# A change to a kernel

A Trainium2 kernel in raw Bass. Each change is traced through the code before it is run; then its result is given, and at the end why.

## The inputs

From the reference program:

~~~python
D_MODEL = 1024
BATCH = 1
SEQ = 512
DEPTH = 1
N_MEM = 256
EPS = 1e-6
GLA_HEADS = 4
GLA_DK = D_MODEL // (2 * GLA_HEADS)
GLA_DV = D_MODEL // GLA_HEADS
GLA_RANK = 16
GLA_GATE_NORM = 16.0
GLA_CHUNK = 64
DSA_HEADS = 8
DSA_KV_HEADS = 2
DSA_HD = D_MODEL // DSA_HEADS
IDX_HEADS = 8
IDX_DIM = 64
TOPK_MAX = 256
Q_BLOCK = 128
REL_BUCKETS = 32
REL_MAX_DIST = 128
X_HEADS = 4
X_HD = D_MODEL // X_HEADS
N_BRANCH = 3
SPLIT_SIZES = (
    GLA_HEADS * GLA_DK,
    GLA_HEADS * GLA_DK,
    GLA_HEADS * GLA_DV,
    GLA_RANK,
    GLA_HEADS * GLA_DV,
    DSA_HEADS * DSA_HD,
    DSA_KV_HEADS * DSA_HD,
    DSA_KV_HEADS * DSA_HD,
    IDX_HEADS * IDX_DIM,
    IDX_DIM,
    IDX_HEADS,
    DSA_HEADS * DSA_HD,
    X_HEADS * X_HD,
    X_HEADS * X_HD,
    N_BRANCH * D_MODEL,
)
W_IN_COLS = 11352
DEPTH_2 = 2
N_A_LAYERS = DEPTH_2 // 2
N_B_LAYERS = DEPTH_2 - N_A_LAYERS
HEAD_DIM = 64
ROPE_THETA = 10000.0
MLSTM_HEADS = 4
MLSTM_DQK = MLSTM_DV // 2
MLSTM_CHUNK = 64
def setup_inputs(seed=0):
    out = dict(first_inputs(seed))
    for name, value in second_inputs(seed + 1).items():
        if name != "x":
            out[name + "_2"] = value
    return out
def setup_inputs(seed=0):
    import zlib
    import numpy as np
    out = dict(_drawn_inputs(seed))
    spreads = {}
    factors = {'g_mem': 5.444,
     'g_mem_2': 3.64,
     'sinks_b_2': 27.334,
     'b_gla_a': 3.147,
     'g_gla': 2.872,
     'g_mlstm_out_2': 3.06,
     'g_kv_2': 8.0}
    for name, (base, spread) in spreads.items():
        noise = np.random.default_rng([zlib.crc32(name.encode()), seed]).standard_normal(out[name].shape)
        drawn = base * np.exp(spread * noise) if base else spread * noise
        out[name] = __import__('jax').numpy.asarray(drawn.astype(out[name].dtype))
    for name, factor in factors.items():
        out[name] = (out[name] * factor).astype(out[name].dtype)
    return out
~~~

## The kernel

This version passes the check below. Parts that the changes do not touch are left out, as marked.

~~~python
import math
from contextlib import ExitStack
import numpy as np
import concourse.bass as bass
from concourse import mybir
F32 = mybir.dt.float32
F32R = mybir.dt.float32r
I32 = mybir.dt.int32
U32 = mybir.dt.uint32
ALU = mybir.AluOpType
ACT = mybir.ActivationFunctionType
AX = mybir.AxisListType
P = 128
# ... lines 14 to 52 left out
def swa_columns():
    order = []
    for block in range(SW_H // 2):
        for half in range(2):
            order.append(6 * (block // 3) + 3 * half + block % 3)
    return order
SWA_ORDER = swa_columns()
def swa_blocks(half):
    return [(t, b) for t in (2 * half, 2 * half + 1) for b in range(0 if t else 1, 2)]
# ... lines 62 to 97 left out
            run("w_in_a", 768, 768)
            full("w_in_a", 2312)
            run("w_in_a", 1536, 768)
        else:
            full("w_kv", 0)
            for c in range(3):
                out.append([("w_in_b", 0, KT, 64 * SWA_ORDER[4 * c + i], 64, 64 * i) for i in range(4)])
                if c == 1:
                    full("w_kv", 256)
            full("w_in_b", 768)
            run("w_mem_kv_1", 0, 2 * C)
        run(f"w_out_{layer}", 0, 1024)
        for c in range(FF // C):
            full(f"w_ffn_in_{layer}", C * c)
            full(f"w_ffn_in_{layer}", FF + C * c)
        for c in range(4):
            for r0, rt in FFN_ROWS:
                full(f"w_ffn_out_{layer}", C * c, r0=r0, rt=rt)
    return out
NS = len(slots())
def first_slot(weight):
    return next(s for s, pieces in enumerate(slots()) if pieces[0][0] == weight)
def slot_width(s):
    return {0: P, first_slot("w_in_a"): GATES}.get(s, C)
PAIRS = FF // C
FIRST, LAST = 2, 2 * PAIRS - 1
PRODUCTS = ([(name, i) for i in range(FIRST, LAST + 1) for name in ("P1", "P2", "P5", "P6", "P4-", "P3-", "P7")]
            + [("P4", LAST), ("P3", LAST)])
DONE = {}
for _name, _i in PRODUCTS:
    if not _name.endswith("-") or _i > FIRST:
# ... lines 129 to 146 stand in the diff
          "act_first": PAIRS - 1, "act_second": PAIRS - 1, "act_hi": PAIRS, "act_lo": PAIRS, "half_hi": 1}
def whole(s):
    return s // 2 - SEVEN // 2 * sum(s >= first_slot(f"w_ffn_in_{layer}") + 2 * PAIRS for layer in range(2))
def value_pieces(c):
    out = []
    for h in range(ML_H):
        a, b = max(C * c, ML_DV * h), min(C * (c + 1), ML_DV * (h + 1))
        if a < b:
            out.append((h, a - ML_DV * h, b - ML_DV * h, a - C * c))
    return out
class Waits:
    def __init__(self, eng, chain):
        self.eng, self.chain, self.at, self.links = eng, chain, {}, 0
    def next(self, sem, by=1):
        self.at[sem.name] = self.at.get(sem.name, 0) + by
        self.eng.wait_ge(sem, self.at[sem.name])
    def link(self, instruction):
        self.links += 1
        instruction.then_inc(self.chain, 1)
        self.eng.wait_ge(self.chain, self.links)
def build(nc, stream, x_in, mem_in, mem2_in, consts, cols, gposts, wup, gmlb, pos_in, line, out):
    ctx = ExitStack()
    with ctx:
        def sb(name, shape, dt=F32):
            return ctx.enter_context(nc.sbuf_tensor(name, shape, dt))
        def region(name, kbytes):
            base = ctx.enter_context(ExitStack())
            def place(tensor, at, shape, dt=F32):
                with ExitStack() as inner:
                    if at:
                        inner.enter_context(nc.sbuf_tensor(f"before_{tensor}", [P, int(at * 256)], F32))
                    return inner.enter_context(nc.sbuf_tensor(tensor, shape, dt))
# ... lines 179 to 181 left out
        raw = sb("raw", [P, 2, KT, C])
# ... lines 183 to 188 left out
        place, close = region("H", 32)
# ... lines 190 to 202 left out
        place, close = region("XR", 16)
# ... lines 204 to 212 left out
        place, close = region("R", 99)
# ... lines 214 to 271 left out
        mo0 = place("mo0", 60, [P, 2, T])
        xpm = place("xpm", 32, [P, 2, NT, M])
        xptm = place("xptm", 40, [P, 2, 2, T])
        yahi = place("yahi", 16, [P, KT, T], F32R)
        yalo = place("yalo", 0, [P, KT, T], F32R)
        ljunk = place("ljunk", 16, [P, ML_DV])
        mk0 = place("mk0", 80, [P, 2, M])
        mv0 = place("mv0", 82, [P, 2, M])
        bhi = place("bhi", 0, [P, KT, T], F32R)
        blo = place("blo", 16, [P, KT, T], F32R)
        sk = place("sk", 32, [P, NT, C])
        sv = place("sv", 36, [P, NT, C])
        sq = place("sq", 40, [P, 3, NT, C])
        qrT = place("qrT", 40, [P, 6, T])
        mqb = place("mqb", 52, [P, 2, T])
        ra = place("ra", 56, [P, NT, C])
        rb = place("rb", 89, [P, NT, C])
        slg0 = place("slg0", 93, [P, 2, 2, C])
        memxb = place("memxb", 70, [P, 2, D])
        memjb = place("memjb", 62, [P, 1, D])
        slg_first = place("slg_first", 66, [P, 2, 2, C])
        so = place("so", 62, [P, 6, T])
        skr = place("skr", 81, [P, NT, C])
        krT = place("krT", 85, [P, 2, T])
        sqra = place("sqra", 32, [P, NT, C])
        xpt1 = [place("xpt1a", 32, [P, 2, T]), place("xpt1b", 81, [P, 2, T])]
        cs = place("cs", 97, [P, 2, NT, 32])
        a32 = place("a32", 0, [P, FFT, T])
        alo = place("alo", 0, [P, FFT, T], F32R)
        ahi = place("ahi", 44, [P, FFT, T], F32R)
        left32 = place("left32", 8, [P, 4, 4, C])
# ... lines 303 to 309 stand in the diff
        hi_places, lo_places = (b_[:, :, :, :].rearrange("p s k c -> p (s k c)").rearrange("p (o k c) -> p o k c", o=8, k=4)
                                for b_ in (whi, wlo))
        def operand_place(name, i, a):
# ... lines 313 to 323 stand in the diff
        gate_act = gated_[:, 0:4, C:T]
        def corner(i, at_):
            if i % 2 == 0:
                return gate_act[:, at_, :]
            return a32[:, i - 1 + at_ // 2, at_ % 2 * C:at_ % 2 * C + C]
        def act_corners(q):
            return a32[:, 2 * q:2 * q + 2, :].rearrange("p j (h t) -> p (j h) t", h=2)
        low = slice(IDX_D, BIAS_ROW + 1)
        ident = K[:, K_ID:K_ID + P]
        u64 = K[:, K_U64:K_U64 + P]
        u128 = K[:, K_U128:K_U128 + P]
        ones = K[:, K_ONE:K_ONE + P]
        swa = K[:, K_SWA:K_SWA + C]
        dcm = K[:, K_DCM:K_DCM + P]
        lcm = K[:, K_LCM:K_LCM + P]
        hot = K[0:BUCKETS, K_HOT:K_HOT + 384]
        inv = K[:, K_INV:K_INV + 32]
        relb_v = V[0:BUCKETS, V_ALL:V_COLS]
        epsv = V[:, V_EPS:V_EPS + 1]
        ss = small[:, 0:16]
        root = small[:, 16:32]
        rstd = small[:, 32:48]
        iwt = small[:, 48:80].rearrange("p (t h) -> p t h", t=NT)
        nmax = small[:, 80:88].rearrange("p (b t) -> p b t", b=2)
        psum_ = small[:, 340:348].rearrange("p (b t) -> p b t", b=2)
        prec = small[:, 360:368].rearrange("p (b t) -> p b t", b=2)
        top8 = small[:, 96:104]
        dec = small[:, 104:136].rearrange("p (h c) -> p h c", h=GLA_H)
        lgt = small[:, 136:168].rearrange("p (t g) -> p t g", t=NT)
        lex = small[:, 184:200].rearrange("p (t h) -> p t h", t=NT)
        lgf = small[:, 200:216].rearrange("p (t h) -> p t h", t=NT)
# ... lines 355 to 375 left out
        S = {}
# ... lines 377 to 397 left out
        for name in COUNTS:
            sem(name)
        def reached(eng, layer):
            def wait(name, count):
                eng.wait_ge(S[name], COUNTS[name] * layer + count)
# ... lines 403 to 405 left out
        def _(pe):
# ... lines 407 to 417 left out
            def gemm_features(hi, lo, groups=(0, P), rows=P, tokens=T, arrival=None, between=None, beside=None):
# ... lines 419 to 421 left out
                for g, c in enumerate(groups):
                    for i, k in enumerate(row_order(m) if arrival is normed else range(KT)):
# ... lines 424 to 433 left out
            def gemm_tokens(hi, lo, width=C, tiles=NT, arrival=None, between=None, beside=None):
# ... lines 435 to 441 left out
                for t in range(tiles):
# ... lines 443 to 445 left out
                    for i, k in enumerate(row_order(m) if arrival is normed_twice else range(KT)):
# ... lines 447 to 470 left out
            def project(hi, lo, first, arrival, parts=(range(4), range(4, KT)), between=None):
                nonlocal n
                for c in range(3):
# ... lines 474 to 480 left out
                    for ks in parts if c == 0 else (range(KT),):
                        if begun == 4 and between:
                            between()
                        for t in range(NT):
                            for i, k in enumerate(ks):
# ... lines 486 to 504 left out
            def turn_normed(src, ready, first=1):
                stored()
                tiles = src.shape[1]
                for t in range(tiles):
                    halved = t == NT - 1
                    w.next(S["xn_half"] if halved else ready)
                    for i, k in enumerate(row_order(m)):
# ... lines 512 to 523 left out
            def cross_head(h, query):
# ... lines 525 to 541 left out
                def values():
                    w.next(S["pt_ready"])
                    for v in range(2):
                        for j in range(2):
                            last = nc.tensor.matmul(PS[:, 6 + v, :], mv[:, j, h * X_HD + v * P:h * X_HD + v * P + P],
                                                    xpt[:, h % 2, j, :], start=(j == 0), stop=(j == 1))
                    last.then_inc(S["pv_psum"], 1)
                return logits, turn, values
            def index_scores(qt, half):
                for h in range(4 * half, 4 * half + 4):
                    if qt > 1 or half:
# ... lines 553 to 695 left out
            def values(u):
                kv, qt = u // NT // 2, u % NT
                w.next(S["pt_ready"])
                if u == 0:
                    pe.wait_ge(pair_free[value_slot % 2], value_slot // 2 + 1)
                for i in range(2):
                    for b in range(qt + 1):
                        last = nc.tensor.matmul(PS[:, 6, i * P:i * P + P], dv[:, b, kv * P:kv * P + P], pt[:, i, b, :],
                                                start=(b == 0), stop=(b == qt))
                last.then_inc(S["pv_psum"], 1)
            def units(first):
                def at(g, late):
                    u = first + g
                    if late:
                        values(u)
# ... lines 711 to 765 left out
            def feed_forward(layer):
# ... lines 767 to 772 left out
                n0, a, free_a, free_b = n, n % 2, m // 2 + 1, (m + 1) // 2 + 1
                bank_a, bank_b = 2 * (m % 2), 2 * ((m + 1) % 2)
                for up in range(2):
# ... lines 776 to 781 left out
                    for j in range(2):
                        for at_, k in enumerate(order):
# ... lines 784 to 793 left out
                def product(i, left, right, bank, begins, ends):
                    o = operand_place(right, i, a)
                    reach("operand_lo", MADE[right, i])
                    for k in range(4):
                        lw, ll = hi_places[:, o, k, :], lo_places[:, o, k, :]
                        rh, rl = (half[:, k, :] for half in left)
# ... lines 800 to 802 left out
                    last.then_inc(S["product_done"], 1)
# ... lines 804 to 811 left out
                def first_block(i):
# ... lines 813 to 816 left out
                    product(i, block(0, 0), "B11", x1(i), True, False)
                def second_block(i):
# ... lines 819 to 822 left out
                    product(i, block(1, 0), "B21", 4, True, True)
                def fifth(i):
# ... lines 825 to 830 left out
                    product(i, left_sum(1), "T1", x3(i), True, False)
                def sixth(i):
# ... lines 833 to 835 left out
                    product(i, left_sum(2), "T2", x1(i), False, False)
                def fourth(i):
                    reach("u3_copied", i - FIRST + 1)
                    product(i, block(1, 1), "T4", x1(i), False, True)
                def third(i):
# ... lines 841 to 843 left out
                    product(i, left_sum(4), "B22", x3(i), False, True)
                def seventh(i):
# ... lines 846 to 848 left out
                    product(i, left_sum(3), "T3", x1(i), False, False)
                for i in range(FIRST, LAST + 1):
# ... lines 851 to 858 left out
                n = n0 + 2 * PAIRS
                def end():
                    fourth(LAST)
                    third(LAST)
# ... lines 863 to 936 left out
            def beside_second_keys(g, late):
# ... lines 938 to 940 left out
                elif (g, late) == (0, 1):
# ... lines 942 to 956 left out
            def heads_step(h, step):
# ... lines 958 to 961 left out
                elif step == 1:
                    w.next(S["lb_ready"])
                    scores(0)
                elif step == 3 and h:
                    w.next(S["hm_ready"])
                    scores(h)
            def beside_first_gate(t):
# ... lines 969 to 973 left out
                elif t == 3:
                    w.next(S["mp_exp"])
                    head_logits(1)
            def beside_second_gate(t):
# ... lines 978 to 980 left out
                elif t == 1:
                    w.next(S["mp_exp"])
                    head_logits(2)
                elif t == 2:
# ... lines 985 to 990 left out
            def beside_third_gate(t):
# ... lines 992 to 994 left out
                elif t == 1:
                    w.next(S["mo_copied"])
                    head_turn(2)
                elif t == 2:
# ... lines 999 to 1018 left out
            def turned_split(k):
                if k == 2:
                    w.next(S["y_lo"], 2)
                elif k in (4, 5, 6):
# ... lines 1023 to 1045 left out
            def logits(u):
                pair_, half = u // 2, u % 2
                if u:
                    w.next(S["lg_ready"])
                for t in (2 * half, 2 * half + 1):
# ... lines 1051 to 1056 left out
            def turn(u):
# ... lines 1058 to 1060 left out
                for i in range(2):
                    for j, (t, b) in enumerate(swa_blocks(u % 2)):
                        last = nc.tensor.transpose(PS[:, 6 + i, j * P:j * P + P], slg[u][:, i, t % 2, b * P:b * P + P], ident)
                last.then_inc(S["p_turned"], 1)
            def values(u):
                w.next(S["pt_ready"])
                if u == 0:
                    pe.wait_ge(pair_free[value_slot % 2], value_slot // 2 + 1)
                for j, (t, b) in enumerate(swa_blocks(u % 2)):
                    for i in range(2):
                        h = SWA_ORDER[2 * (u // 2) + i]
                        ro, kv = slice(SW_HD * (h % 2), SW_HD * (h % 2) + SW_HD), h // 3
                        last = nc.tensor.matmul(PS[ro, 6, (t % 2) * P:(t % 2) * P + P], sv[:, t + b - 1, kv * SW_HD:(kv + 1) * SW_HD],
                                                spt[:, i, j, :], start=(b == 0 or t == 0), stop=(b == 1))
                last.then_inc(S["pv_psum"], 1)
# ... lines 1076 to 1102 left out
            def beside_second_queries(site):
                if site == 5:
                    turn_rotated(sqra)
                elif site == 7:
                    w.next(S["rot_copied"], 2)
                    logits(0)
            def beside_values(site):
                if site == 1:
                    logits(1)
                elif site == 6:
                    turn(0)
            def beside_third_queries(site):
                if site == 0:
                    logits(2)
                elif site == 1:
                    values(0)
                    turn_rotated(skr)
                elif site == 2:
# ... lines 1121 to 1124 left out
                elif site == 3:
                    values(1)
                elif site == 4:
                    logits(4)
                    turn(2)
                elif site == 5:
                    w.next(S["hlo_ready"], 4)
                    turn_memory_half(4)
                    values(2)
                elif site == 7:
                    turn(3)
                    logits(5)
            def beside_memory_queries(site):
                if site == 0:
                    values(3)
                elif site == 1:
                    turn(4)
                elif site == 2:
                    logits(6)
                    values(4)
                    turn_rotated(sqra)
                elif site == 3:
                    logits(7)
                    turn(5)
                elif site == 5:
                    values(5)
                    w.next(S["rot_copied"], 2)
                    logits(8)
                elif site == 6:
                    turn(6)
            def beside_memory_keys(site):
                if site == 0:
                    values(6)
                    logits(9)
                elif site == 2:
                    turn(7)
                elif site == 6:
                    values(7)
                elif site == 7:
                    logits(10)
            def beside_memory_values(site):
                if site == 0:
                    turn(8)
                elif site == 2:
                    values(8)
# ... lines 1170 to 1182 left out
            values(9)
# ... lines 1184 to 1186 left out
            values(10)
# ... lines 1188 to 1195 left out
            values(11)
# ... lines 1197 to 1207 left out
        def _(act):
            w = Waits(act, S["act_chain"])
            n = m = 0
            def copy(out_, in_, scale=1.0, func=ACT.Copy):
                return nc.scalar.activation(out_, in_, func, scale=scale)
            def split(s):
                if s < NS:
# ... lines 1215 to 1218 left out
                    copy(whi[:, s % 2, :, cols_], raw[:, s % 2, :, cols_])\
# ... lines 1220 to 1350 left out
            def index_relu(qt, half):
                for h in range(4 * half, 4 * half + 4):
                    if qt > 1 or half:
# ... lines 1354 to 1449 left out
            for u in range(4 * NT):
# ... lines 1451 to 1453 left out
                elif u in (2, 6, 10):
                    store_features(dq, (u + 2) // 4, DSA_HD ** -0.5, splits=False)
                elif u % 2 == 0:
# ... lines 1457 to 1473 left out
            for h in range(X_H):
                if h + 1 < X_H:
                    store_features(xq, h + 1, X_HD ** -0.5)
                else:
                    z_store()
                cross_turned(h)
                if h + 1 < X_H:
                    cross_exps(h + 1)
                cross_output(h)
            w.next(S["o_copied"], X_H)
            output_upper(xo, 0)
            for c in range(1, 4):
                z_store()
                output_upper(xo, c)
            merge(last=True)
            project(junk1, 4, lambda: memory_roots(memxa, memja, 2))
            def feed_forward(gain, layer, more=True):
                nonlocal n, m
                reach = reached(act, layer)
                n0, a, free_b = n, n % 2, (m + 1) // 2 + 1
                bank_a, bank_b = 2 * (m % 2), 2 * ((m + 1) % 2)
                upper(gain, hhi)
                split(n + 1)
                act.wait_ge(S["hlo_ready"], LOWER[layer])
                for k in range(4, KT):
                    last = copy(h32[:, k, :], PS[:, k, :], V[:, gain + k:gain + k + 1])
                last.then_inc(S["left_kept"], 1)
                computed()
                copy(a32[:, 0:2, :], pair(), func=ACT.Silu).then_inc(pair_free[m % 2], 1)
                n, m = n + 2, m + 2
# ... lines 1504 to 1528 stand in the diff
                operand("T3", FIRST)
                def copy_p1(i):
                    reach("product_done", DONE["P1", i])
                    if i > FIRST:
                        reach("c11_added", i - FIRST)
                    copy(p1_copy, PS[:, bank_a + i % 2, 0:C]).then_inc(S["p1_copied"], 1)
                def copy_u2(i):
                    reach("product_done", DONE["P6", i])
                    if i >= FIRST + 2:
                        reach("c12_added", i - 1 - FIRST)
                    copy(u2_copy[i % 2], PS[:, bank_a + i % 2, 0:C]).then_inc(S["u2_copied"], 1)
                def copy_u3(i):
                    reach("product_done", DONE["P7", i])
                    if i > FIRST:
                        reach("c22_added", i - FIRST)
                    copy(u3_copy, PS[:, bank_a + i % 2, 0:C]).then_inc(S["u3_copied"], 1)
                def take_c21(i):
                    q = i // 2
                    reach("product_done", DONE["P4", i])
                    if i % 2 == 0 and q > 1:
                        reach("act_second", q - 1)
                    copy(corner(i, 1), PS[:, bank_a + i % 2, 0:C], func=ACT.Copy if i % 2 else ACT.Silu)\
                        .then_inc(S["c21_taken"], 1)
                def silu_first(i):
                    reach("c11_added", i - FIRST + 1)
                    reach("c22_added", i - FIRST + 1)
                    copy(gate_act[:, 0::3, :], gate_act[:, 0::3, :], func=ACT.Silu).then_inc(S["silu_first"], 1)
                def silu_second(i):
                    reach("c12_added", i - FIRST + 1)
                    copy(gate_act[:, 2, :], gate_act[:, 2, :], func=ACT.Silu).then_inc(S["silu_second"], 1)
                def upper_act(q):
                    if q:
                        reach("act_first", q)
                        reach("act_second", q)
                    else:
                        act.wait_ge(pair_free[bank_b // 2], free_b)
                    copy(ahi[:, 2 * q:2 * q + 2, :], a32[:, 2 * q:2 * q + 2, :]).then_inc(S["act_hi"], 1)
                def out_split(s, product_):
                    rows = FFT - 2 * KT if s == n0 + 2 * PAIRS else KT
                    act.wait_ge(raw_ready[s % 2], 16 * (s // 2 + 1))
                    reach("product_done", DONE[product_])
                    if rows == KT:
                        copy(whi[:, s % 2, 0:4], raw[:, s % 2, 0:4]).then_inc(S["half_hi"], 1)
                        copy(whi[:, s % 2, 4:KT], raw[:, s % 2, 4:KT]).then_inc(hi_ready[s % 2], 1)
                    else:
                        copy(whi[:, s % 2, 0:rows], raw[:, s % 2, 0:rows]).then_inc(hi_ready[s % 2], 1)
                for i in range(FIRST, LAST + 1):
# ... lines 1576 to 1591 stand in the diff
                        take_c21(i - 1)
                    operand("T4", i)
                    if more_slots:
                        operand("B22", i + 1)
                    if gate_before:
                        silu_second(i - 1)
                    copy_u3(i)
                    if more_slots:
                        operand("T3", i + 1)
                    if i in (6, 10, 14):
                        upper_act((i - 6) // 4)
                n = n0 + 2 * PAIRS
                for q in range(3, 7):
                    upper_act(q)
                take_c21(LAST)
                out_split(n + 1, ("P3", LAST))
                for q in range(7, PAIRS):
                    upper_act(q)
                root_table()
                for c in range(4):
                    for r0, rows in FFN_ROWS:
                        if c == 3 and r0 + rows == FFT:
                            break
                        computed()
                        if r0 + rows == FFT:
                            o_squares(c, PS[:, 4 * ((c + 1) % 2):4 * ((c + 1) % 2) + 4, 0:C], junk2)
                        if c < 3 or r0 == 0:
                            split(n + 2)
                        n += 1
                last_slot(0, junk2, o_ffn, more)
            def store_keys(j):
# ... lines 1623 to 1708 left out
            for before, ks in ((0, row_order(m)[:1]), (1, row_order(m)[1:])):
                split_before = w.at[S["norm_turned"].name] + before
                upper(V_KV, hhi, ks)
                for i, k in enumerate(ks):
# ... lines 1713 to 1732 left out
            def exps(u):
                w.next(S["lg_ready"])
                pair_, half = u // 2, u % 2
                for i in range(2):
                    h = SWA_ORDER[2 * pair_ + i]
                    for t in range(2):
                        j, l_ = 2 * i + t, slg[u][:, i, t, 0 if half or t else P:C]
                        nc.scalar.activation(l_, l_, ACT.Exp, bias=nmax[:, half, j:j + 1], scale=-1.0,
                                             accum_out=psum_[:, half, j:j + 1])
                    last = nc.scalar.activation(esink[:, half, 2 * i:2 * i + 2], nmax[:, half, 2 * i:2 * i + 2], ACT.Exp,
# ... lines 1743 to 1845 left out
        def _(dve):
# ... lines 1847 to 1849 left out
            def split(s):
                if s < NS:
                    dve.wait_ge(hi_ready[s % 2], whole(s) + 1)
                    cols_ = slice(0, slot_width(s))
                    V_.tensor_tensor(wlo[:, s % 2, :, cols_], raw[:, s % 2, :, cols_], whi[:, s % 2, :, cols_], ALU.subtract)\
# ... lines 1855 to 1869 left out
            def norm_last_rows(dst):
# ... lines 1871 to 1873 left out
                for half, signal in ((slice(0, D // 2), "xn_half"), (slice(D // 2, D), "xn_ready")):
                    V_.tensor_scalar(dst[:, t, half], X[:, t, half], rstd[:, at_:at_ + 1], None, ALU.mult).then_inc(S[signal], 1)
# ... lines 1876 to 1878 left out
            def lower(gain, hi, lo, ks=None):
                for k in ks or row_order(m):
                    w.next(S["hhi_ready"])
                    V_.scalar_tensor_tensor(lo[:, k, :], PS[:, k, 0:hi.shape[2]], V[:, gain + k:gain + k + 1],
                                            hi[:, k, :], ALU.mult, ALU.subtract).then_inc(S["hlo_ready"], 1)
            def take_output(o, c, banks, free):
                for half in (slice(0, 2), slice(2, 4)):
                    w.next(S["o_sq"], 2)
                    last = V_.tensor_tensor(o[:, half, c * C:(c + 1) * C], banks[:, half],
                                            gpost[:, c * C:(c + 1) * C].unsqueeze(1).broadcast_to([P, 2, C]), ALU.mult)
                last.then_inc(free, 1)
            def last_slot(o, normed, bank, more):
# ... lines 1891 to 1903 left out
                if quarter:
                    s = n + 1
                    dve.wait_ge(hi_ready[s % 2], whole(s) + 1)
                    V_.tensor_tensor(wlo[:, s % 2, 0:2], raw[:, s % 2, 0:2], whi[:, s % 2, 0:2], ALU.subtract)
# ... lines 1908 to 1912 left out
                elif quarter:
                    V_.tensor_tensor(wlo[:, n % 2, 2:4], raw[:, n % 2, 2:4], whi[:, n % 2, 2:4], ALU.subtract).then_inc(S["lo_half"], 1)
# ... lines 1915 to 1927 left out
            def output_part(src, c, hi, lo_):
                w.next(S["y_hi"])
                V_.tensor_tensor(lo_, src[:, 2 * c:2 * c + 2, :], hi, ALU.subtract).then_inc(S["y_lo"], 1)
# ... lines 1931 to 1939 left out
            def merge(branch, beside=None, ahead=None):
                nonlocal n, m
                for c in range(4):
# ... lines 1943 to 1958 left out
                    if branch == 2:
                        w.next(S["y_hi"])
                        V_.tensor_tensor(dlo[:, 2 * c:2 * c + 2, :], mc, dhi[:, 2 * c:2 * c + 2, :], ALU.subtract)\
                            .then_inc(S["y_lo"], 1)
            def scale(u, p, count, sink=False):
                w.next(S["p_exp"])
                sums, r = psum_[:, u % 2, 0:count], prec[:, u % 2, 0:count]
                if sink:
                    w.link(V_.tensor_tensor(r, sums, esink[:, u % 2, :], ALU.add))
                    sums = r
                w.link(V_.reciprocal(r, sums))
# ... lines 1970 to 1973 left out
            def lower_memory(gain, hi, lo):
                for k in range(KT):
                    w.next(S["hhi_ready"])
                    V_.scalar_tensor_tensor(lo[:, k, :], PS[:, 4 + k % 4, k // 4 * C:k // 4 * C + C], V[:, gain + k:gain + k + 1],
                                            hi[:, k, :], ALU.mult, ALU.subtract).then_inc(S["hlo_ready"], 1)
# ... lines 1979 to 1982 left out
            def index_sum(qt, half):
                score = seen(qt)
                for h in range(4 * half, 4 * half + 4):
# ... lines 1986 to 2015 left out
            V_.scalar_tensor_tensor(la[:, :, :], PS[:, 4:8, :], 0.0, lscr[:, :, :], ALU.min, ALU.subtract)\
# ... lines 2017 to 2149 left out
            w.next(S["o_copied"], X_H)
            z_products(xo)
            merge(2)
            def feed_forward(gain, loads, layer, more=True):
                nonlocal n, m
                reach = reached(dve, layer)
                n0, a = n, n % 2
                bank_a, bank_b = 2 * (m % 2), 2 * ((m + 1) % 2)
                lower(gain, hhi, hlo)
                split(n + 1)
                a11, a12, a21, a22 = (h32[:, 4 * k:4 * k + 4, t * C:t * C + C] for t, k in ((0, 0), (0, 1), (1, 0), (1, 1)))
                s1, s2, s3, s4 = (left32[:, j] for j in range(4))
                reach("left_again", 2)
                reach("left_kept", 1)
                V_.tensor_tensor(s1, a21, a22, ALU.add).then_inc(S["left_sum"], 1)
                V_.tensor_tensor(s3, a11, a21, ALU.subtract).then_inc(S["left_sum"], 1)
                reach("left_sum", 1)
                V_.tensor_tensor(s2, s1, a11, ALU.subtract).then_inc(S["left_sum"], 1)
                reach("left_sum", 3)
                V_.tensor_tensor(s4, a12, s2, ALU.subtract).then_inc(S["left_sum"], 1)
                def late_sum(name, i):
                    s = n0 + i
                    dve.wait_ge(raw_ready[s % 2], 16 * (s // 2 + 1))
                    before = i - 2 if name == "T4" else i - 1
                    if before >= FIRST:
                        reach("operand_lo", MADE[name, before])
                    if name == "T4":
                        reach("sum_made", SUMS["T2", i])
                        reach("late_sum", SUMS["T3", i])
                    b12, b21, b22 = quarter(s, 0, 1), quarter(s, 1, 0), quarter(s, 1, 1)
# ... lines 2180 to 2199 stand in the diff
                V_.tensor_tensor(a32[:, 0:2, :], PS[:, bank_b:bank_b + 2, :], a32[:, 0:2, :], ALU.mult)\
                    .then_inc(pair_free[bank_b // 2], 1)
                n, m = n + 2, m + 2
                left(4, 4)
                operand("B22", FIRST)
                late_sum("T3", FIRST)
                late_sum("T4", FIRST)
                operand("T3", FIRST)
                def add_c11(i):
                    if i > FIRST and i % 2 == 0:
                        reach("act_first", i // 2 - 1)
                    reach("product_done", DONE["P2", i])
                    reach("p1_copied", i - FIRST + 1)
                    V_.tensor_tensor(corner(i, 0), PS[:, 4, 0:C], p1_copy, ALU.add).then_inc(S["c11_added"], 1)
                def add_c22(i):
                    if i > FIRST and i % 2 == 0:
                        reach("act_first", i // 2 - 1)
                    reach("product_done", DONE["P5", i])
                    reach("u3_copied", i - FIRST + 1)
                    V_.tensor_tensor(corner(i, 3), PS[:, bank_b + i % 2, 0:C], u3_copy, ALU.add).then_inc(S["c22_added"], 1)
                def add_c12(i):
                    if i > FIRST and i % 2 == 0:
                        reach("act_second", i // 2 - 1)
                    reach("product_done", DONE["P3", i])
                    reach("u2_copied", i - FIRST + 1)
                    V_.tensor_tensor(corner(i, 2), PS[:, bank_b + i % 2, 0:C], u2_copy[i % 2], ALU.add).then_inc(S["c12_added"], 1)
                def act_first(i):
                    q = i // 2
                    reach("silu_first", q)
                    reach("c11_added", i - FIRST + 1)
                    reach("c22_added", i - FIRST + 1)
                    V_.tensor_tensor(act_corners(q)[:, 0::3, :], act_corners(q)[:, 0::3, :], gate_act[:, 0::3, :], ALU.mult)\
                        .then_inc(S["act_first"], 1)
                def act_second(i):
                    q = i // 2
                    reach("silu_second", q)
                    reach("c21_taken", i - FIRST + 1)
                    reach("c12_added", i - FIRST + 1)
                    V_.tensor_tensor(act_corners(q)[:, 1:3, :], act_corners(q)[:, 1:3, :], gate_act[:, 1:3, :], ALU.mult)\
                        .then_inc(S["act_second"], 1)
                def lower_act(q):
                    reach("act_hi", q + 1)
                    V_.tensor_tensor(alo[:, 2 * q:2 * q + 2, :], a32[:, 2 * q:2 * q + 2, :], ahi[:, 2 * q:2 * q + 2, :], ALU.subtract)\
                        .then_inc(S["act_lo"], 1)
                def out_split(s):
                    rows = FFT - 2 * KT if s == n0 + 2 * PAIRS else KT
                    first = 0
                    if rows == KT:
                        reach("half_hi", 1)
                        V_.tensor_tensor(wlo[:, s % 2, 0:4], raw[:, s % 2, 0:4], whi[:, s % 2, 0:4], ALU.subtract)
                        first = 4
                    dve.wait_ge(hi_ready[s % 2], whole(s) + 1)
                    V_.tensor_tensor(wlo[:, s % 2, first:rows], raw[:, s % 2, first:rows], whi[:, s % 2, first:rows], ALU.subtract)\
                        .then_inc(lo_ready[s % 2], 1)
                for i in range(FIRST, LAST + 1):
                    more_slots = i < LAST
                    up_before = i > FIRST and i % 2 == 0
                    if i > FIRST:
# ... lines 2258 to 2270 stand in the diff
                        out_split(n0 + 2 * PAIRS)
                    operand("T4", i)
                    if i > FIRST:
                        add_c12(i - 1)
                    if up_before:
                        act_second(i - 1)
                    if more_slots:
                        operand("B22", i + 1)
                        operand("T3", i + 1)
                    if i in (6, 10, 14):
                        lower_act((i - 6) // 4)
                n = n0 + 2 * PAIRS
                add_c22(LAST)
                for q in range(3, 7):
                    lower_act(q)
                act_first(LAST)
                add_c12(LAST)
                out_split(n + 1)
                act_second(LAST)
                for q in range(7, PAIRS):
                    lower_act(q)
                dve.wait_ge(S["gpost_loaded"], 16 * loads)
                for c in range(4):
                    for r0, rows in FFN_ROWS:
                        if c == 3 and r0 + rows == FFT:
                            break
                        if r0 + rows == FFT:
                            take_output(o_ffn, c, PS[:, 4 * ((c + 1) % 2):4 * ((c + 1) % 2) + 4, 0:C], S["ffo_free"])
                        if c < 3 or r0 == 0:
                            split(n + 2)
# ... lines 2301 to 2344 left out
            def lower_heads(c, b):
                for i in range(2):
                    k = 2 * c + i
                    w.next(S["y_hi"])
                    V_.scalar_tensor_tensor(yalo[:, k, :], PS[:, b + i, :], gml[:, k:k + 1], yahi[:, k, :],
                                            ALU.mult, ALU.subtract).then_inc(S["y_lo"], 1)
# ... lines 2351 to 2357 left out
            V_.scalar_tensor_tensor(lgf, lgt[:, :, 4:8], 0.0, lex, ALU.min, ALU.subtract).then_inc(S["logf_ready"], 1)
            w.next(S["cl_psum"])
            for t in range(NT):
                last = V_.tensor_tensor(bi[:, t, t, :], lgt[:, t, 0:4], PS[:, 4, 4 * t:4 * t + 4], ALU.subtract)
# ... lines 2362 to 2438 left out
            def rotate_sums(dst, turned=0):
# ... lines 2440 to 2442 left out
                V_.tensor_tensor(y[:, :, :, 0, :], xc[:, :, :, 0, :], xs[:, :, :, 0, :], ALU.subtract)
                V_.tensor_tensor(y[:, :, :, 1, :], xc[:, :, :, 1, :], xs[:, :, :, 1, :], ALU.add).then_inc(S["rope_done"], 1)
                w.next(S["rope_done"])
            def peaks(u):
# ... lines 2447 to 2449 left out
                half = u % 2
                for i in range(2):
                    h = SWA_ORDER[2 * (u // 2) + i]
                    for t in range(2):
                        k0, j = 0 if half or t else P, 2 * i + t
                        last = V_.tensor_tensor_reduce(slg[u][:, i, t, k0:], PS[:, 4 + i, t * C + k0:(t + 1) * C], swa[:, k0:],
                                                       -1.0, nsink[:, h:h + 1], ALU.add, ALU.min, nmax[:, half, j:j + 1])
# ... lines 2457 to 2468 left out
            def lower_half(first):
                b = 2 * ((m + 1) % 2)
                for i in range(4):
                    w.next(S["hhi_ready"])
                    k = first + i
                    V_.scalar_tensor_tensor(mlob[:, k, :], PS[:, b + i % 2, i // 2 * C:i // 2 * C + C], V[:, V_MEM1 + k:V_MEM1 + k + 1],
                                            mhib[:, k, :], ALU.mult, ALU.subtract).then_inc(S["hlo_ready"], 1)
# ... lines 2476 to 2534 left out
        def _(pool):
# ... lines 2536 to 2540 left out
            def second_half(stage, s):
                pool.wait_ge(S["xn_ready"], NT * (stage + 1))
                pool.wait_ge(hi_ready[s % 2], whole(s) + 1)
                pool.tensor_tensor(wlo[:, s % 2, 4:KT], raw[:, s % 2, 4:KT], whi[:, s % 2, 4:KT], ALU.subtract)
                w.next(S["lo_half"])
                pool.memset(small[:, 500:501], 0.0).then_inc(lo_ready[s % 2], 1)
            def block_sums(layer):
                reach = reached(pool, layer)
                n0 = first_slot(f"w_ffn_in_{layer}")
# ... lines 2550 to 2552 left out
                def block_sum(name, i):
                    s = n0 + i
                    before = i - 1
                    pool.wait_ge(raw_ready[s % 2], 16 * (s // 2 + 1))
                    if before >= FIRST:
                        reach("operand_lo", MADE[name, before])
                    if name == "T2":
                        reach("sum_made", SUMS["T1", i])
                        if before >= FIRST:
                            reach("late_sum", SUMS["T4", before])
                    elif i > FIRST:
                        reach("sum_made", SUMS["T2", i - 1])
                    b11, b12, b22 = quarter(s, 0, 0), quarter(s, 0, 1), quarter(s, 1, 1)
                    x, y = (b12, b11) if name == "T1" else (b22, plain_sum("T1", i))
                    pool.tensor_tensor(plain_sum(name, i), x, y, ALU.subtract).then_inc(S["sum_made"], 1)
                def release(i):
                    s = n0 + i
                    reach("operand_lo", MADE["B22", i])
                    reach("late_sum", SUMS["T4", i])
                    pool.memset(small[:, 502 + i % 2:503 + i % 2], 0.0).then_inc(lo_ready[s % 2], 1)
                for i in range(FIRST, LAST + 1):
                    block_sum("T1", i)
                    block_sum("T2", i)
                    if i > FIRST:
                        release(i - 1)
                release(LAST)
# ... lines 2579 to 2615 left out
        def _(sp):
# ... lines 2617 to 2621 left out
            sp.dma_start(raw[:, 0, :, 0:P], stream[0, 0].rearrange("p (k c) -> p k c", k=KT)[:, :, 0:P]).then_inc(raw_ready[0], 16)
            sp.wait_ge(S["x_loaded3"], 16)
            sp.dma_start(raw[:, 1], stream[0, 1]).then_inc(raw_ready[1], 16)
# ... lines 2625 to 2630 left out
            with sp.Fori(1, NS // 2) as i:
                for p in range(2):
                    sp.wait_ge(lo_ready[p], i)
                    sp.dma_start(raw[:, p], stream[bass.ds(i, 1), p]).then_inc(raw_ready[p], 16)
            if NS % 2:
                sp.wait_ge(lo_ready[0], NS // 2)
                sp.dma_start(raw[:, 0], stream[NS // 2, 0]).then_inc(raw_ready[0], 16)
# ... lines 2638 to 2662 left out
def kernel(**inputs):
# ... lines 2664 to 2673 left out
    for s, pieces in enumerate(slots()):
        for name, row, tiles, column, width, place in pieces:
# ... lines 2676 to 2707 left out
~~~

## The check

Each version is built for the chip and then run in the instruction-level simulator with its race detector on. The run must end, and the outputs must be finite and agree with the reference within bounds. A version can fail by a data race, a semaphore race, a deadlock, NaN or inf, wrong values, a read of memory that it has not written, or a refusal by the build. The simulator fills memory that was never written with NaN and refuses most reads of bytes that still belong to an earlier tile.

## Change 1, to the kernel above

~~~diff
--- before.py
+++ after.py
@@ -129,18 +129,20 @@
         DONE[_name[:2], _i - _name.endswith("-")] = len(DONE) + 1
 MADE = {}
 for _i in range(FIRST, LAST + 2):
-    for _name in ("B11", "B21", "T1", "T2", "T4-", "B22", "T3"):
-        if _name == "T4-" and _i > FIRST:
-            MADE["T4", _i - 1] = len(MADE) + 1
-        elif _name != "T4-" and _i <= LAST:
-            MADE[_name, _i] = len(MADE) + 1
+    for _names in (("B11", "B21"), ("T1", "T2"), ("T4-",), ("B22",), ("T3",)):
+        _count = max(MADE.values(), default=0) + 1
+        if _names == ("T4-",) and _i > FIRST:
+            MADE["T4", _i - 1] = _count
+        elif _names != ("T4-",) and _i <= LAST:
+            for _name in _names:
+                MADE[_name, _i] = _count
 SUMS = {}
 for _i in range(FIRST, LAST + 1):
     for _at, _name in enumerate(("T1", "T2", "T3", "T4")):
         SUMS[_name, _i] = 2 * (_i - FIRST) + _at % 2 + 1
 SEVEN = LAST + 1 - FIRST
 LOWER = (5 * KT, 9 * KT)
-COUNTS = {"product_done": len(DONE), "operand_hi": len(MADE), "operand_lo": len(MADE), "sum_made": 2 * (LAST - 1), "late_sum": 2 * (LAST - 1),
+COUNTS = {"product_done": len(DONE), "operand_hi": max(MADE.values()), "operand_lo": max(MADE.values()), "sum_made": 2 * (LAST - 1), "late_sum": 2 * (LAST - 1),
           "left_kept": 1, "left_again": 2, "left_sum": 4, "left_hi": 4, "left_lo": 4,
           "p1_copied": SEVEN, "u2_copied": SEVEN, "u3_copied": SEVEN, "c21_taken": SEVEN, "c11_added": SEVEN,
           "c22_added": SEVEN, "c12_added": SEVEN, "silu_first": PAIRS - 1, "silu_second": PAIRS - 1,
@@ -303,7 +305,8 @@
         h32 = place("h32", 24, [P, KT, T])
         shi, slo = ([place(f"s{half}{j + 1}", 56 + 8 * j + 4 * i, [P, 4, C], F32R) for j in range(4)]
                     for i, half in enumerate(("hi", "lo")))
-        sums = {name: place(name, 88 + 2 * j, [P, 4, P]) for j, name in enumerate(("T1", "T2", "T3", "T4a", "T4b"))}
+        two_sums = place("two_sums", 88, [P, 8, P])
+        sums = {name: place(name, 92 + 2 * j, [P, 4, P]) for j, name in enumerate(("T3", "T4a", "T4b"))}
         close()
         slg = [slg0, slg_first] + [slg0, slg1] * 5
         PS = ctx.enter_context(nc.psum_tensor("PS", [P, 8, 512], F32))
@@ -313,11 +316,22 @@
             b = 1 - a
             return {"B11": 4 * a, "B21": 4 * a + 1, "T1": 4 * a + 2, "T2": 4 * a + 3,
                     "T3": 4 * b, "T4": 4 * b + 1, "B22": 4 * b + 2 + i % 2}[name]
+        def places(half, name, i, a):
+            o = operand_place(name, i, a)
+            if name in ("B11", "T1"):
+                return half[:, o:o + 2].rearrange("p o k c -> p (o k) c")
+            return half[:, o]
         def quarter(slot, k, c):
             return raw[:, slot % 2, 4 * k:4 * k + 4, c * P:c * P + P]
         def plain_sum(name, i):
+            if name in ("T1", "T2"):
+                return two_sums[:, 0:4, :] if name == "T1" else two_sums[:, 4:8, :]
             return sums[{"T4": "T4a" if i % 2 else "T4b"}.get(name, name)][:, :, :]
         def operand32(name, i, n0):
+            if name == "B11":
+                return raw[:, (n0 + i) % 2, :, 0:P]
+            if name == "T1":
+                return two_sums[:, :, :]
             return plain_sum(name, i) if name[0] == "T" else quarter(n0 + i, int(name[1]) - 1, int(name[2]) - 1)
         p1_copy, u3_copy = copies[:, 0, C:T], copies[:, 3, C:T]
         u2_copy = [copies[:, 1 + i, C:T] for i in range(2)]
@@ -1504,25 +1518,23 @@
                 def operand(name, i):
                     s, o = n0 + i, operand_place(name, i, a)
                     if name[0] == "T":
-                        reach("sum_made" if name in ("T1", "T2") else "late_sum", SUMS[name, i])
+                        reach("sum_made" if name == "T1" else "late_sum", SUMS["T2" if name == "T1" else name, i])
                     else:
                         act.wait_ge(raw_ready[s % 2], 16 * (s // 2 + 1))
-                    last = {"B11": ("P1", i - 1), "B21": ("P2", i - 1), "T1": ("P5", i - 1), "T2": ("P6", i - 1),
+                    last = {"B11": ("P2", i - 1), "T1": ("P6", i - 1),
                             "T3": ("P7", i - 1), "T4": ("P4", i - 1), "B22": ("P3", i - 2)}[name]
                     if last in DONE:
                         reach("product_done", DONE[last])
                     else:
                         act.wait_ge(slot_used[o // 4], whole(n0 + (o // 4 + a) % 2) + 1)
-                    copy(hi_places[:, o], operand32(name, i, n0)).then_inc(S["operand_hi"], 1)
+                    copy(places(hi_places, name, i, a), operand32(name, i, n0)).then_inc(S["operand_hi"], 1)
                 def left(j):
                     reach("left_sum", (1, 3, 2, 4).index(j) + 1)
                     copy(shi[j - 1][:, :, :], left32[:, j - 1]).then_inc(S["left_hi"], 1)
                 operand("B11", FIRST)
-                operand("B21", FIRST)
                 left(1)
                 operand("T1", FIRST)
                 left(2)
-                operand("T2", FIRST)
                 left(3)
                 left(4)
                 operand("B22", FIRST)
@@ -1576,16 +1588,13 @@
                     more_slots = i < LAST
                     gate_before = i > FIRST and i % 2
                     copy_p1(i)
-                    if more_slots:
-                        operand("B11", i + 1)
                     if gate_before:
                         silu_first(i - 1)
                     if more_slots:
-                        operand("B21", i + 1)
-                        operand("T1", i + 1)
+                        operand("B11", i + 1)
                     copy_u2(i)
                     if more_slots:
-                        operand("T2", i + 1)
+                        operand("T1", i + 1)
                     else:
                         out_split(n0 + 2 * PAIRS, ("P6", LAST))
                     if i > FIRST:
@@ -2180,20 +2189,17 @@
                     x, y = (b22, b12) if name == "T3" else (b21, plain_sum("T2", i))
                     V_.tensor_tensor(plain_sum(name, i), x, y, ALU.subtract).then_inc(S["late_sum"], 1)
                 def operand(name, i):
-                    o = operand_place(name, i, a)
                     reach("operand_hi", MADE[name, i])
-                    V_.tensor_tensor(lo_places[:, o], operand32(name, i, n0), hi_places[:, o], ALU.subtract)\
-                        .then_inc(S["operand_lo"], 1)
+                    V_.tensor_tensor(places(lo_places, name, i, a), operand32(name, i, n0), places(hi_places, name, i, a),
+                                     ALU.subtract).then_inc(S["operand_lo"], 1)
                 def left(j, nth):
                     reach("left_hi", nth)
                     V_.tensor_tensor(slo[j - 1][:, :, :], left32[:, j - 1], shi[j - 1][:, :, :], ALU.subtract)\
                         .then_inc(S["left_lo"], 1)
                 operand("B11", FIRST)
-                operand("B21", FIRST)
                 left(1, 1)
                 operand("T1", FIRST)
                 left(2, 2)
-                operand("T2", FIRST)
                 left(3, 3)
                 dve.wait_ge(pair_free[bank_a // 2], m // 2 + 1)
                 dve.wait_ge(slot_used[(n0 + 1) % 2], whole(n0 + 1) + 1)
@@ -2258,13 +2264,10 @@
                         add_c22(i - 1)
                     if up_before:
                         act_first(i - 1)
+                    add_c11(i)
                     if more_slots:
                         operand("B11", i + 1)
-                    add_c11(i)
-                    if more_slots:
-                        operand("B21", i + 1)
                         operand("T1", i + 1)
-                        operand("T2", i + 1)
                         late_sum("T3", i + 1)
                         late_sum("T4", i + 1)
                     else:
~~~

### Trace

1. The hunks, in order.
- `MADE`: B11/B21 share one count, T1/T2 share one. `COUNTS` for `operand_hi` and `operand_lo` become `max(MADE.values())`.
- Region R: `two_sums` [P, 8, P] at 88; T3, T4a, T4b at 92, 94, 96.
- New `places` returns merged views of `whi` and `wlo` for B11 and T1; `plain_sum` returns the halves of `two_sums` for T1 and T2; `operand32` returns merged views of `raw` for B11 and of `two_sums` for T1.
- ScalarE `operand`: new `sum_made` count, new `last` table, merged copy; the B21 and T2 calls go, in the prologue and the loop; B11 moves behind `silu_first`.
- VectorE `operand`: merged subtract; the B21 and T2 calls go; `add_c11(i)` moves ahead of B11.

2. `MADE` by hand. At i = 2: B11 = B21 = 1, T1 = T2 = 2, T4- is skipped, B22 = 3, T3 = 4. At i = 3: B11 = 5, T1 = 6, T4(2) = 7, B22 = 8, T3 = 9. At i = 4: 10, 11, T4(3) = 12, 13, 14. FFT = 22 follows from `a32` filling 44 KiB at 2 KiB a row, so PAIRS = 11 and LAST = 21. Then i = 21 gives 95, 96, T4(20) = 97, 98, 99, and i = 22 gives T4(21) = 100. The total is 20 slots × 5 = 100.

3. Do the increments match? ScalarE prologue: B11(2), T1(2), B22(2), T3(2) give 1 to 4. Trip i = 2: B11(3), T1(3), T4(2), B22(3), T3(3) give 5 to 9. Trip 21 makes only T4(21), the 100th. VectorE has the same order in its prologue and loop. `COUNTS[name] * layer` offsets layer 1 by 100, the number incremented in layer 0. Each semaphore has a single incrementing engine.

4. Space. `two_sums` is 8 × 128 × 4 = 4096 bytes, 88 to 92 KiB, the bytes of the old T1 (88 to 90) and T2 (90 to 92). T3, T4a, T4b stay at 92, 94, 96 and end at 98 of 99. `slo[3]` starts at 56 + 24 + 4 = 84 and ends at 88. No byte has moved.

5. Shapes and indices. `hi_places` is [p, 8, 4, 128], with C = 256. `half[:, o:o + 2]` merged is [p, 8, 128], contiguous, so `(o k)` has one step of 128. For B11, o = 4a: rows 0 to 3 land in place 4a, rows 4 to 7 in place 4a + 1, which is B21. The source `raw[:, (n0 + i) % 2, :, 0:P]` is [p, 8, 128]; k 0 to 3 is `quarter(s, 0, 0)`, k 4 to 7 is `quarter(s, 1, 0)`. For T1, o = 4a + 2 and T2 = 4a + 3, matching `two_sums[:, 0:4]` and `[:, 4:8]`. Dtypes are as before, all operands are SBUF from partition 0, with two free dims.

6. Who writes `two_sums` first? GpSimd `block_sum` writes both halves through `plain_sum`, under the new name. ScalarE reads them after `reach("sum_made", SUMS["T2", i])`, which is 2 at i = 2 and 40 at i = 21: both increments of slot i. T2(i) itself waits on `SUMS["T1", i]`. VectorE reads after `operand_hi` ≥ `MADE["T1", i]`, which follows that copy. Overwrite: `reach("operand_lo", MADE[name, before])` is 2 for both T1(3) and T2(3), the merged subtract, which follows the merged copy. T2 also keeps its wait on `late_sum` T4(before).

7. Overwrite of the hi places. B11(i+1) waits on P2(i), T1(i+1) on P6(i). The removed waits were P1(i) and P5(i), which have smaller `DONE` counts on the same semaphore: for i = 2, P1 = 1, P2 = 2, P5 = 3, P6 = 4. The Trainium skill, "PSUM — Partial Sum Buffer", states that matmuls start and complete in program order, and the increment sits on `last`. Each product waited for `operand_lo`, so the VectorE read of the old hi place is finished too. At FIRST, `last` is not in `DONE` and `slot_used[o // 4]` is waited on; o // 4 = a covers places 4a to 4a + 3. The lo places follow through `operand_hi`.

8. Refill of `raw`. `release(i)` waits on `operand_lo` ≥ `MADE["B22", i]` (3, 8, …), above `MADE["B11", i]` (1, 5, …), so both merged reads of slot i end before `lo_ready` lets the DMA in. The read side keeps `raw_ready[s % 2]`.

9. Can the new order deadlock? ScalarE trip i: `copy_p1(i)`, `silu_first(i-1)` for odd i, B11(i+1), `copy_u2(i)`, T1(i+1), `take_c21(i-1)`, T4(i), B22(i+1). VectorE trip i: `add_c22(i-1)`, `act_first(i-1)` for even i, `add_c11(i)`, B11(i+1), T1(i+1), the late sums, T4(i), `add_c12(i-1)`.
- `add_c11(i)` needs P2(i) and `p1_copied`; neither needs B11(i+1). Its `act_first` count i // 2 − 1 was issued on an earlier trip or just ahead on VectorE.
- `silu_first(i-1)` needs `add_c22(i-1)`, first in the VectorE trip, which needs P5(i-1) and `copy_u3(i-1)` from the previous ScalarE trip.
- B11(i+1) needs P2(i) and `raw_ready` of slot i+1, hence `release(i-1)`. GpSimd issues that after T2(i), which needs `operand_lo` T1(i-1) and `late_sum` T4(i-1), both from VectorE trip i-2. `release(i-1)` needs `late_sum` T4(i-1) and B22(i-1), also trip i-2.
- `copy_u2(i)` needs P6(i). P5(i) and P6(i) need `MADE["T1", i]`, made in trip i-1. T1(i+1) needs `sum_made` T2(i+1), which needs `operand_lo` T1(i) and `late_sum` T4(i) from VectorE trip i-1.

10. The waits of P1, P2, P5 and P6 on bank reuse are left out (lines 813 to 835). Bank x3(i) was last read by `add_c12(i-2)` in VectorE trip i-1, bank 4 by `add_c11(i-1)`, and x1(i) by `take_c21(i-2)` in ScalarE trip i-1. P5(i) in bank `bank_b + i % 2` does not touch the bank of `add_c22(i-1)`. All of these readers lie in earlier trips, ahead of the moved instructions.

11. Prologue. ScalarE T1(2) now waits on `sum_made` 2 before `left(2)`. GpSimd T2(2) needs only `raw_ready` and T1(2), since `before` = 1 < FIRST; lines 2550 to 2552 are left out and stand ahead of T1(2), which was already waited on at this point. B11(2) needs the same `slot_used[a]` that both halves needed. VectorE consumes in the same order: B11, `left(1, 1)`, T1, `left(2, 2)`.

12. Did a removed wait order anything else? `add_c11(i)` carries its own waits for `p1_copy`, bank 4 and `corner(i, 0)`. VectorE `late_sum` T4 waits for `sum_made` T2 itself. `out_split` on the last trip keeps `DONE["P6", LAST]`, after which places 4a to 4a + 3 are dead. ScalarE `take_c21(i-1)` and T4(i) wait on P4(i-1) directly. The dropped B21 and T2 calls waited on P2, P6, `raw_ready` and `sum_made` T2, and the merged calls take all four over.

13. Weighing. Counts, bytes, shapes and values agree, and no cycle appears in the printed waits. The riskiest new access is the merged write of places 4a + 2 and 4a + 3 together with the read of all of `two_sums`; it is closed by `"T1": ("P6", i - 1)` and by the wait on `SUMS["T2", i]`. The forecast is a pass.

Verdict before the run: it passes the check (chance of passing: 88 in 100).

### Result

The version passed the check. It also gave the right result on a Trainium2 chip.

## Why change 1 passed

A near version read memory that it had not written, or went out of bounds:

~~~text
RuntimeError: Attempt to read data for sbuf tensor two_sums (id: 236) accessed memory that's potentially conflicting with
  - T1 (line 180, 
~~~

From that version to this one:

~~~diff
--- before.py
+++ after.py
@@ -307,5 +307,5 @@
                     for i, half in enumerate(("hi", "lo")))
         two_sums = place("two_sums", 88, [P, 8, P])
-        sums = {name: place(name, 88 + 2 * j, [P, 4, P]) for j, name in enumerate(("T1", "T2", "T3", "T4a", "T4b"))}
+        sums = {name: place(name, 92 + 2 * j, [P, 4, P]) for j, name in enumerate(("T3", "T4a", "T4b"))}
         close()
         slg = [slg0, slg_first] + [slg0, slg1] * 5
@@ -325,4 +325,6 @@
             return raw[:, slot % 2, 4 * k:4 * k + 4, c * P:c * P + P]
         def plain_sum(name, i):
+            if name in ("T1", "T2"):
+                return two_sums[:, 0:4, :] if name == "T1" else two_sums[:, 4:8, :]
             return sums[{"T4": "T4a" if i % 2 else "T4b"}.get(name, name)][:, :, :]
         def operand32(name, i, n0):
~~~

The easiest place to break is the new merged read in `operand32`, `return two_sums[:, :, :]`. The simulator accepts it only if both halves were written as `two_sums`. The first lines of `plain_sum` do that: `two_sums[:, 0:4, :] if name == "T1" else two_sums[:, 4:8, :]`. GpSimd's `block_sum` writes through that view, and ScalarE reads after `sum_made` reaches `SUMS["T2", i]` (2 at i = 2), which covers both writes.

The near version lacked those lines and kept T1 at 88 and T2 at 90 in `sums`. GpSimd wrote the sums as T1 and T2, and the read came as `two_sums`, 4096 bytes a partition over the same 88 to 92 KiB. The message names this pair: a read of `two_sums` conflicting with T1. The instruction is not named; it is likely ScalarE's copy in `operand("T1", FIRST)`.

The rule comes from the check and the message: the simulator refuses most reads of bytes that still belong to another tensor. In the first kernel T1 was written and read under one name, through `plain_sum`. The near version's addresses and waits are the same, so the chip would likely have read the right sums (no chip run of it is shown). This version's chip run was right.

The trace in hindsight. The forecast was right, and step 6 decided it: it asked who writes `two_sums` under that name, found `plain_sum`, and tied the read to `SUMS["T2", i]`. Step 4 showed that no byte moved, which holds for the near version too; that version differed only in keeping the names T1 and T2 on those bytes and writing through them.

One step is false in part. Step 10 names `take_c21(i-2)` as the last reader of x1(i). That holds for P1, but P6(i) adds into the same bank after `copy_p1(i)` has read it, and that copy is in ScalarE trip i, not an earlier trip. It stands first in that trip, ahead of the moved instructions, so the conclusion of the step holds.

Step 10 rested on left-out lines (the waits of P1, P2, P5, P6) and named the earlier readers of their banks by inference. Step 7's FIRST case rested on the unprinted increments of `slot_used`, step 11 on the unprinted head of `block_sums`, and step 5's dtype remark on unprinted declarations. The run ended with no race reported, which settles the deadlock doubt of steps 9 to 11 for the simulator; the chip run gave the right result.

To carry over. When two placed tensors are merged into one new tensor so that one instruction reads both, check that every writer is redirected to slices of the new name and the old names leave those bytes, and that the merged read waits on the later of the two producers' counts.
